# A change to a kernel

A Trainium2 kernel in raw Bass for eight cores. Each change is traced through the code before it is run; then its result is given, and at the end why.

## The inputs

From the reference program:

~~~python
D_MODEL = 1024
BATCH = 1
SEQ = 512
DEPTH = 1
CONV_GROUPS = 8
ATTN_HEADS = 8
HEAD_DIM = D_MODEL // (CONV_GROUPS + ATTN_HEADS)
CONV_WIDTH = CONV_GROUPS * HEAD_DIM
ATTN_WIDTH = ATTN_HEADS * HEAD_DIM
MIX_WIDTH = CONV_WIDTH + ATTN_WIDTH
IN_WIDTH = 3 * CONV_WIDTH + 3 * ATTN_WIDTH
CONV_K = 3
MOBA_BLOCK = 256
MOBA_TOPK = 3
ATTN_Q_CHUNK = 64
PEER_HEADS = 8
PEER_NKEYS = 128
PEER_N_EXPERTS = PEER_NKEYS * PEER_NKEYS
PEER_DKEY = 256
PEER_TOPK = 16
PEER_TOKEN_CHUNK = 128
NORM_EPS = 1e-6
NEG_INF = -1e30
kernel_name = "hybrid_conv_moba_peer_block"
_drawn_inputs = setup_inputs
def setup_inputs(seed: int = 0) -> dict:
    key = jax.random.key(seed)
    ks = jax.random.split(key, 16)
    D = D_MODEL
    def nrm(k, shape, scale):
        return jax.random.normal(k, shape, jnp.float32) * scale
    return {
        "x": nrm(ks[0], (BATCH, SEQ, D), 1.0),
        "c": nrm(ks[1], (BATCH, D), 1.0),
        "ada_w": nrm(ks[2], (DEPTH, D, 6 * D), 0.5 * D ** -0.5),
        "ada_b": nrm(ks[3], (DEPTH, 6 * D), 0.02),
        "mix_pre_gain": 1.0 + nrm(ks[4], (DEPTH, D), 0.02),
        "mix_post_gain": 1.0 + nrm(ks[5], (DEPTH, D), 0.02),
        "w_in": nrm(ks[6], (DEPTH, D, IN_WIDTH), D ** -0.5),
        "conv_w": nrm(ks[7], (DEPTH, CONV_K, CONV_WIDTH), CONV_K ** -0.5),
        "group_gain": 1.0 + nrm(ks[8], (DEPTH, MIX_WIDTH), 0.02),
        "w_out": nrm(ks[9], (DEPTH, MIX_WIDTH, D), MIX_WIDTH ** -0.5),
        "ffn_pre_gain": 1.0 + nrm(ks[10], (DEPTH, D), 0.02),
        "ffn_post_gain": 1.0 + nrm(ks[11], (DEPTH, D), 0.02),
        "peer_wq": nrm(ks[12], (DEPTH, D, PEER_HEADS * PEER_DKEY), D ** -0.5),
        "peer_keys": nrm(ks[13], (DEPTH, PEER_HEADS, 2, PEER_NKEYS, PEER_DKEY // 2), (PEER_DKEY // 2) ** -0.5),
        "peer_u": nrm(ks[14], (DEPTH, PEER_N_EXPERTS, D), D ** -0.5),
        "peer_v": nrm(ks[15], (DEPTH, PEER_N_EXPERTS, D), D ** -0.5),
    }
def setup_inputs(seed=0):
    import zlib
    import numpy as np
    out = dict(_drawn_inputs(seed))
    spreads = {}
    factors = {}
    for name, (base, spread) in spreads.items():
        noise = np.random.default_rng([zlib.crc32(name.encode()), seed]).standard_normal(out[name].shape)
        drawn = base * np.exp(spread * noise) if base else spread * noise
        out[name] = __import__('jax').numpy.asarray(drawn.astype(out[name].dtype))
    for name, factor in factors.items():
        out[name] = (out[name] * factor).astype(out[name].dtype)
    return out
~~~

## The kernel

This version passes the check below. Parts that the changes do not touch are left out, as marked.

~~~python
from contextlib import ExitStack
import numpy as np
import concourse.bass as bass
from concourse import mybir
from concourse.alu_op_type import AluOpType as ALU
ACT = mybir.ActivationFunctionType
F32 = mybir.dt.float32
F16 = mybir.dt.float16
BF16 = mybir.dt.bfloat16
U32 = mybir.dt.uint32
AX = mybir.AxisListType
CORES = 8
P = 128
D = 1024
T = 512
OWN = T // CORES
HALO = 2
KC = D // P
TT = T // P
BANK = 512
HD = 64
HEADS = 8
PAIRS = HEADS // 2
CONV = 512
HALF = D // 2
GROUPS = D // HD
PH = 8
PG = PH // 2
NK = 128
K16 = 16
EPS = 1e-6
NEG = -1e30
LOG_EXP_TABLES = 6
W_SCALE = 256.0
PG1, PG1P, PGG, PG2, PG2P, PB, PC, PL, NPAR = 0, 8, 16, 24, 32, 40, 88, 96, 97
SH1, SC1, GT1, SH2, SC2, GT2 = (8 * j for j in range(6))
SLOT = 2048
STREAM = ([("ada", SC1), ("ada", SH1), ("k", 0), ("v", 0), ("ada", SC1 + 2), ("ada", SH1 + 2),
# ... lines 39 to 41 left out
          + [("ada", SH2 + 2 * j) for j in range(4)] + [("wout", j) for j in (0, 2, 1, 3)]
          + [("wq", j) for j in (0, 4, 1, 5, 2, 6, 3, 7)] + [("ada", GT2 + 2 * j) for j in range(4)])
WIN_COL = {"gb": 0, "gc": 512, "hx": 1024, "q": 1536, "k": 2048, "v": 2560}
SLOT_AT = {s: n for n, s in enumerate(STREAM)}
RING = 12
ADA_SEEN = list(np.cumsum([2 * (kind == "ada") for kind, _ in STREAM]))
W_SEEN = list(np.cumsum([kind != "ada" for kind, _ in STREAM]))
RELEASED = [0, 1, 4, 5, 6, 7, 2, 3, 10, 11, 16, 17, 18, 19, 8, 21, 9, 22, 23, 12, 13, 24, 14, 15, 20, 28, 25, 29, 30,
            26, 27, 31] + list(range(32, len(STREAM)))
SLOT_OF, TURN_OF = list(range(RING)), [1] * RING
for n in range(RING, len(STREAM)):
    SLOT_OF.append(SLOT_OF[RELEASED[n - RING]])
    TURN_OF.append(TURN_OF[RELEASED[n - RING]] + 1)
LAST_USE = RELEASED[len(STREAM) - RING:]
BLOCKS = PG * K16
BATCH = 2
BATCHES = BLOCKS // BATCH
W_BUFS = 8 // BATCH
SPLIT = BLOCKS - BATCH
PQ_COLS = (slice(0, 2 * P), slice(2 * P, 4 * P), slice(4 * P, 8 * P))
PQ_HEADS = ((0,), (1,), (2, 3))
class Chain:
    def __init__(self, eng, sem):
        self.eng, self.sem, self.n = eng, sem, 0
    def mark(self, ins):
        self.n += 1
        ins.then_inc(self.sem, 1)
        return self.n
    def settle(self, n=None):
        self.eng.wait_ge(self.sem, self.n if n is None else n)
    def link(self, ins):
        self.mark(ins)
        self.settle()
def build(nc, xT, par, conv_row, mask_row, keys, stream, uv, out):
    with ExitStack() as ctx:
        def sb(name, shape, dt=F32):
            return ctx.enter_context(nc.sbuf_tensor(name, shape, dt))
        def sem(name):
            return ctx.enter_context(nc.semaphore(name))
        psum = ctx.enter_context(nc.psum_tensor("psum", [P, 8 * BANK], F32))
        def bank(b, n=1):
            return psum[:, BANK * b:BANK * (b + n)]
        ring = sb("ring", [P, RING, SLOT])
        hT = sb("hT", [P, KC, T])
# ... lines 86 to 89 left out
        rows = sb("rows", [P, 4, HALF])
        x_sb = sb("x_sb", [P, HALF])
        h2 = sb("h2", [P, HALF])
        tmp = sb("tmp", [P, HALF])
        silu_col = sb("silu_col", [P, KC])
        silu_c = sb("silu_c", [P, D])
        keys_sb = sb("keys_sb", [P, 2 * PH, NK])
        par_sb = sb("par_sb", [P, NPAR])
        mod = sb("mod", [P, 48])
# ... lines 99 to 103 left out
        ident = sb("ident", [P, P])
# ... lines 105 to 119 left out
        norm = sb("norm", [P, 3])
# ... lines 121 to 161 left out
        s_ada = sem("mod_column_ready")
        s_mod = sem("mod_ready")
# ... lines 164 to 199 left out
        s_row = sem("row_spread")
        s_rowev = sem("row_ready")
        s_half = sem("half_sums_ready")
        s_whole = sem("token_sums_ready")
        s_nrstd = sem("token_rstd_ready")
# ... lines 205 to 214 left out
        s_idx = sem("row_indices_ready")
        s_gate = sem("gate_exp_ready")
        s_gath = [sem(f"block_in{j}") for j in range(RING)]
        s_vrow = [sem(f"last_v_in{j}") for j in range(BATCH)]
        s_hidx = sem("half_row_indices_ready")
        s_dot = sem("dot_ready")
        s_gelu = sem("gelu_ready")
        s_wd = sem("weights_ready")
        s_vacc = sem("v_row_added")
        s_fin = sem("out_ready")
        s_out = sem("out_stored")
        s_dve = sem("dve_chain")
        s_act = sem("act_chain")
        s_pool = sem("pool_chain")
        def landed(eng, kind, j):
            n = SLOT_AT[(kind, j)]
            eng.wait_ge(s_slot[SLOT_OF[n]], 16 * TURN_OF[n])
            return ring[:, SLOT_OF[n], :]
        def low_part(w):
            return w[:, 0:SLOT // 2].bitcast(F16)
        def block(n):
            return ring[:, SLOT_OF[LAST_USE[n % RING]], :]
        def u_rows(eng, n):
            eng.wait_ge(s_gath[n % RING], 16 * (n // RING + 1))
            return block(n)[:, 0:D]
        def v_rows(eng, n):
            if n >= SPLIT:
                eng.wait_ge(s_vrow[n - SPLIT], 16)
            else:
                eng.wait_ge(s_gath[n % RING], 16 * (n // RING + 1))
            return block(n)[:, D:2 * D]
        KEY_BANK, VALUE_BANK, ATT_BANK, PROB_BANK = (4, 5, 6, 7), (0, 1, 2, 3), (0, 1, 2, 3), (0, 1, 2, 3)
        SILU_BANK, TAP_BANK, OWN_BANK = 1, (3, 4, 5), 6
        STAT_BANK, GBQ_BANK, QT_BANK, GC_BANK, HX_BANK, CONV_BANK, PV_BANK = 0, 4, 5, 6, 7, 4, 5
        YT_BANK, MIX_BANK, SUM_BANK, ROW_BANK, H2T_BANK, TWIN_BANK = (6, 7), 4, 5, (0, 1, 2, 3), 6, 0
        PQ_BANK, PQT_BANK, SCORE_BANK, V_BANK, LAST_SUM_BANK = (4, 7, 3), (2, 6, 2), (5, 4, 7, 2), 6, 5
        program = ctx.enter_context(nc.Block())
        @program.sync
        def _(sp):
            for j in range(KC // 2):
                sp.dma_start(hT[:, 2 * j:2 * j + 2, :], xT[:, 2 * j:2 * j + 2, :]).then_inc(s_x[j], 16)
            for n, (kind, j) in enumerate(STREAM):
                if n >= RING:
                    last = RELEASED[n - RING]
                    if STREAM[last][0] == "ada":
                        sp.wait_ge(s_ada, int(ADA_SEEN[last]))
                    else:
                        sp.wait_ge(s_wused, int(W_SEEN[last]))
                sp.dma_start(ring[:, SLOT_OF[n], :], stream[n]).then_inc(s_slot[SLOT_OF[n]], 16)
                if (kind, j) == ("ada", GT1 + 6):
                    sp.dma_start(keys_sb[:, :, :], keys).then_inc(s_keys, 16)
            sp.wait_ge(s_fin, 1)
            sp.dma_start(out[:, 0:HALF // 2], tmp[:, 0:HALF // 2]).then_inc(s_out, 16)
            sp.wait_ge(s_out, 32)
        @program.gpsimd
        def _(pool):
            ch = Chain(pool, s_pool)
            ch.link(pool.memset(ones[:, :], 1.0))
            ch.link(pool.memset(eps_sb[:, :], EPS))
            ch.link(pool.memset(q_blk[:, :, :], 0.0))
            ch.link(pool.memset(ident[:, :], 0.0))
            ch.link(pool.affine_select(out=ident[:, :], in_=ident[:, :], compare_op=ALU.not_equal, fill=1.0,
                                       base=0, pattern=[[-1, P]], channel_multiplier=1))
            for a in range(2):
                ch.link(pool.tensor_tensor(out=twins[:, OWN * a:OWN * a + OWN], in0=ident[:, 0:OWN],
                                           in1=ident[:, OWN:P], op=ALU.add))
            ch.link(pool.tensor_copy(twins_bf[:, :], twins[:, :]))
            pool.iota(iota16[:, :], pattern=[[1, K16]], base=0, channel_multiplier=0,
                      allow_small_or_imprecise_dtypes=True).then_inc(s_const, 1)
            ch.link(pool.memset(ones_bf[:, :], 1.0))
            ch.link(pool.memset(later[:, :], 0.0))
            ch.link(pool.affine_select(out=later[:, :], in_=later[:, :], compare_op=ALU.is_ge, fill=NEG,
                                       base=0, pattern=[[-1, OWN]], channel_multiplier=1))
            pool.tensor_copy(later_bf[:, :], later[:, :]).then_inc(s_later, 1)
            for n in range(BLOCKS):
                g, k = n // K16, n % K16
                if k % 8 == 0:
                    pool.wait_ge(s_idx, 2 * g + k // 8 + 1)
                if n < RING:
                    last = LAST_USE[n]
                    if STREAM[last][0] == "ada":
                        pool.wait_ge(s_ada, int(ADA_SEEN[last]))
                    else:
                        pool.wait_ge(s_wused, int(W_SEEN[last]))
                else:
                    pool.wait_ge(s_vacc, n - RING + 1)
                if n < SPLIT:
                    pool.indirect_dma_start(out=block(n), out_offset=None, in_=uv,
                                            in_offset=bass.IndirectOffsetOnAxis(ap=row_idx[:, g, k:k + 1], axis=0)
                                            ).then_inc(s_gath[n % RING], 16)
                else:
                    if n == SPLIT:
                        pool.wait_ge(s_hidx, 1)
                    pool.indirect_dma_start(
                        out=block(n)[:, 0:D], out_offset=None, in_=uv_half,
                        in_offset=bass.IndirectOffsetOnAxis(ap=half_idx[:, 0, n - SPLIT:n - SPLIT + 1], axis=0)
                    ).then_inc(s_gath[n % RING], 16)
            for j in range(BATCH):
                pool.indirect_dma_start(
                    out=block(SPLIT + j)[:, D:2 * D], out_offset=None, in_=uv_half,
                    in_offset=bass.IndirectOffsetOnAxis(ap=half_idx[:, 1, j:j + 1], axis=0)
                ).then_inc(s_vrow[j], 16)
        @program.scalar
        def _(act):
            ch = Chain(act, s_act)
            tmp_sq = h2[:, :]
            def log_exp_tables():
                act.add_instruction(mybir.InstLoadActFuncSet(
                    name=nc.get_next_instruction_name(), engine=mybir.EngineType.Activation, ins=[], outs=[],
                    act_func_set_id=LOG_EXP_TABLES))
            def inverse_root(dst, src, width, part=slice(0, P)):
                ch.link(act.activation(dst, src, ACT.Ln, bias=eps_sb[part, :], scale=1.0 / width))
                return act.activation(dst, dst, ACT.Exp, scale=-0.5)
            act.dma_start(par_sb[:, :], par).then_inc(s_par, 16)
            act.dma_start(taps_row.rearrange("p t n -> p (t n)"), conv_row).then_inc(s_conv_in, 16)
            act.dma_start(mask_sb[:, :], mask_row).then_inc(s_mask, 16)
            act.wait_ge(s_par, 16)
            act.activation(silu_col[:, :], par_sb[:, PC:PC + KC], ACT.Silu).then_inc(s_silu, 1)
            log_exp_tables()
            for kc in range(KC):
# ... lines 335 to 349 left out
            def modulate(kc):
                act.wait_ge(s_hmod, kc // 2 + 1)
                act.wait_ge(s_h32, kc + 1)
                scaled, shift = sq[:, kc % 2, :], mod[:, SH1 + kc:SH1 + kc + 1]
                act.activation(h_hi[:, kc, :], scaled, ACT.Identity, bias=shift).then_inc(s_hhi, 1)
                act.activation(h_own[:, kc, :], scaled[:, 0:OWN + HALO], ACT.Identity, bias=shift).then_inc(s_hown, 1)
            def weight_high(kind, half):
                act.activation(w_hi[kind][:, half, :], landed(act, kind, half), ACT.Copy, scale=W_SCALE
                               ).then_inc(s_whi, 1)
# ... lines 359 to 368 left out
            act.wait_ge(s_mask, 16)
            act.activation(mask_bf[:, :], mask_sb[:, :], ACT.Copy).then_inc(s_maskbf, 1)
            act.wait_ge(s_wused, 3)
            for j in range(TT):
                act.activation(kT[:, j, :], bank(KEY_BANK[j]), ACT.Copy, scale=1.0 / W_SCALE).then_inc(s_kT, 1)
            act.wait_ge(s_wused, 4)
            for j in range(TT):
                act.activation(v_tok[:, j, :], bank(VALUE_BANK[j]), ACT.Copy, scale=1.0 / W_SCALE).then_inc(s_v, 1)
            act.wait_ge(s_wused, 8)
            act.activation(gbq_sb[OWN:P, :], bank(GBQ_BANK)[OWN:P, :], ACT.Copy, scale=HD ** -0.5).then_inc(s_gbq, 1)
            act.activation(gbq_sb[0:OWN, :], bank(GBQ_BANK)[0:OWN, :], ACT.Copy).then_inc(s_gbq, 1)
            act.wait_ge(s_qtr, 1)
            q_t = bank(QT_BANK).rearrange("p (h t) -> p h t", t=P)
            act.activation(q_blk[0:HD, :, 0:OWN], q_t[0:HD, :, OWN:P], ACT.Copy).then_inc(s_qblk, 1)
            act.activation(q_blk[HD:P, :, OWN:P], q_t[HD:P, :, OWN:P], ACT.Copy).then_inc(s_qblk, 1)
            for hp in range(PAIRS):
                act.wait_ge(s_nmax, hp + 1)
                act.activation(probs[:, hp, :], bank(ATT_BANK[hp]), ACT.Exp, bias=negmax[:, hp:hp + 1],
                               accum_out=psums[:, hp:hp + 1]).then_inc(s_exp, 1)
            act.wait_ge(s_wused, 10)
            act.activation(gc_sb[0:OWN + HALO, :], bank(GC_BANK)[0:OWN + HALO, :], ACT.Copy).then_inc(s_gc, 1)
            for hp in range(PAIRS):
                act.wait_ge(s_ptr, hp + 1)
                act.activation(probsT[:, hp, :], bank(PROB_BANK[hp]), ACT.Copy).then_inc(s_pT, 1)
            act.wait_ge(s_gss, 1)
            inverse_root(gsum[0:OWN, :], gsum[0:OWN, :], HD, slice(0, OWN)).then_inc(s_grstd, 1)
            act.wait_ge(s_pv, 1)
            act.activation(y_sq[OWN:P, :], bank(PV_BANK)[OWN:P, :], ACT.Square).then_inc(s_ya, 1)
            act.wait_ge(s_gss, 2)
            inverse_root(gsum[OWN:P, :], gsum[OWN:P, :], HD, slice(OWN, P)).then_inc(s_grstd, 1)
            def modulation_row(r):
                act.wait_ge(s_row, r + 1)
                act.activation(rows[:, r, :], bank(ROW_BANK[r]), ACT.Copy).then_inc(s_rowev, 1)
            def token_norm(r, src, sum_bank):
                act.activation(tmp_sq, src, ACT.Square, accum_out=norm[:, r:r + 1]).then_inc(s_half, 1)
                act.wait_ge(s_whole, r + 1)
                inverse_root(norm[:, r:r + 1], bank(sum_bank)[:, 0:1], D).then_inc(s_nrstd, 1)
            modulation_row(0)
            modulation_row(1)
# ... lines 408 to 414 left out
            for j, cols in enumerate(PQ_COLS):
# ... lines 416 to 418 left out
                else:
                    act.wait_ge(s_wused, 16 + 4 * j)
                act.activation(pq[:, cols], bank(PQ_BANK[j])[:, 0:n], ACT.Copy).then_inc(s_pq, 1)
                act.wait_ge(s_pqtr, j + 1)
                act.activation(pqT[:, cols], bank(PQT_BANK[j])[:, 0:n], ACT.Copy).then_inc(s_pqT, 1)
            def gate_exp(g):
                act.wait_ge(s_idx, 2 * g + 2)
                act.activation(gate[:, g, :], best_v[:, g, :], ACT.Exp, bias=neg_best[:, g:g + 1],
                               accum_out=gate_sum[:, g:g + 1]).then_inc(s_gate, 1)
            gate_exp(0)
            modulation_row(3)
            gate_exp(1)
            for b in range(BATCHES):
                g, k = b * BATCH // K16, b * BATCH % K16
                if k == 0 and 1 <= g < PG - 1:
                    gate_exp(g + 1)
                act.wait_ge(s_dot, (b + 1) * BATCH)
                act.activation(gelu[:, g, k:k + BATCH], dots[:, g, k:k + BATCH], ACT.Gelu_apprx_tanh
                               ).then_inc(s_gelu, 1)
            log_exp_tables()
            act.wait_ge(s_vacc, BLOCKS)
            token_norm(2, bank(V_BANK), LAST_SUM_BANK)
            act.wait_ge(s_fin, 2)
            act.dma_start(out[:, HALF // 2:HALF], tmp[:, HALF // 2:HALF]).then_inc(s_out, 16)
        @program.vector
        def _(dve):
            ch = Chain(dve, s_dve)
            def ada_slot(first, silu=silu_c[:, :]):
                w = landed(dve, "ada", first)
                for j in range(2):
                    col = first + j
                    dve.tensor_tensor_reduce(out=w[:, D * j:D * j + D], in0=w[:, D * j:D * j + D],
                                             in1=silu, scale=1.0, scalar=0.0, op0=ALU.mult, op1=ALU.add,
                                             accum_out=mod[:, col:col + 1]).then_inc(s_ada, 1)
            def add_bias(col, n=8):
                dve.wait_ge(s_ada, int(ADA_SEEN[SLOT_AT[("ada", col + n - 2)]]))
                return dve.tensor_tensor(mod[:, col:col + n], mod[:, col:col + n], par_sb[:, PB + col:PB + col + n],
                                         ALU.add)
            def scale_of(col, gain, n=8):
                return dve.scalar_tensor_tensor(out=mod[:, col:col + n], in0=mod[:, col:col + n], scalar=1.0,
                                                in1=par_sb[:, gain:gain + n], op0=ALU.add, op1=ALU.mult)
            def gate_of(col, gain):
                return dve.tensor_tensor(mod[:, col:col + 8], mod[:, col:col + 8], par_sb[:, gain:gain + 8], ALU.mult)
            sq_sum = h2[:, :]
            for kc in range(1, KC):
                dve.wait_ge(s_sq, kc + 1)
                if kc > 1:
                    dve.wait_ge(s_sqsum, kc - 1)
                dve.tensor_tensor(sq_sum, sq[:, 0, :] if kc == 1 else sq_sum, sq[:, kc % 2, :], ALU.add
                                  ).then_inc(s_sqsum, 1)
            def scale_h(kc):
                if kc >= 2:
                    dve.wait_ge(s_hown, kc - 1)
                    dve.wait_ge(s_hlo, kc - 1)
                dve.scalar_tensor_tensor(out=sq[:, kc % 2, :], in0=hT[:, kc, :], scalar=mod[:, SC1 + kc:SC1 + kc + 1],
                                         in1=rstd[:, :], op0=ALU.mult, op1=ALU.mult).then_inc(s_h32, 1)
            def low_of_h(kc):
                dve.wait_ge(s_hhi, kc + 1)
                dve.scalar_tensor_tensor(out=h_lo[:, kc, :], in0=sq[:, kc % 2, :],
                                         scalar=mod[:, SH1 + kc:SH1 + kc + 1], in1=h_hi[:, kc, :],
                                         op0=ALU.add, op1=ALU.subtract).then_inc(s_hlo, 1)
            def weight_low(kind, half, done):
                w = landed(dve, kind, half)
                dve.wait_ge(s_whi, 2 * half + (1 if kind == "k" else 2))
                dve.scalar_tensor_tensor(out=low_part(w), in0=w, scalar=W_SCALE, in1=w_hi[kind][:, half, :],
                                         op0=ALU.mult, op1=ALU.subtract).then_inc(done, 1)
            dve.wait_ge(s_par, 16)
            dve.wait_ge(s_spread, 1)
            for j in range(4):
# ... lines 488 to 493 left out
                ada_slot(SH1 + 2 * j, silu)
                add_bias(SH1 + 2 * j, 2).then_inc(s_hmod, 1)
                if j == 0:
                    dve.wait_ge(s_rstd, 1)
# ... lines 498 to 500 left out
                if j == 0:
                    dve.tensor_copy(silu_c[:, :], bank(SILU_BANK, 2)).then_inc(s_siluc, 1)
                low_of_h(2 * j)
                if j == 0:
# ... lines 505 to 514 left out
            ch.link(add_bias(GT1))
            gate_of(GT1, PG1P).then_inc(s_mod, 1)
            for j in range(4):
                ada_slot(SC2 + 2 * j)
            ch.link(add_bias(SC2))
            scale_of(SC2, PG2).then_inc(s_mod, 1)
            for hp in range(PAIRS):
                dve.wait_ge(s_score, hp + 1)
# ... lines 523 to 541 left out
            ada_slot(SH2 + 6)
            add_bias(SH2).then_inc(s_mod, 1)
            def transposed(a):
                dve.wait_ge(s_ytr, a + 1)
                half = slice(KC // 2 * a, KC // 2 * a + KC // 2)
                dve.tensor_tensor(yT[:, half, :], bank(YT_BANK[a])[:, 0:PAIRS * OWN].rearrange("p (k t) -> p k t", t=OWN),
                                  par_sb[:, PGG:PGG + KC][:, half].unsqueeze(2).to_broadcast([P, KC // 2, OWN]),
                                  ALU.mult).then_inc(s_yT, 1)
            dve.wait_ge(s_conv, 1)
            dve.wait_ge(s_gbq, 2)
            ch.link(dve.tensor_tensor(y[0:OWN, :], bank(CONV_BANK)[0:OWN, :], gbq_sb[0:OWN, :], ALU.mult))
            def group_sums(part):
                dve.tensor_reduce(gsum[part, :], y_sq[part, :].rearrange("p (g d) -> p g d", d=HD), AX.X, ALU.add
                                  ).then_inc(s_gss, 1)
            def group_scaled(part, src):
                dve.tensor_tensor(y[part, :].rearrange("p (g d) -> p g d", d=HD),
                                  src.rearrange("p (g d) -> p g d", d=HD),
                                  gsum[part, :].unsqueeze(2).to_broadcast([OWN, GROUPS // 2, HD]), ALU.mult
                                  ).then_inc(s_y, 1)
# ... lines 561 to 570 left out
            transposed(1)
            dve.wait_ge(s_rowev, 1)
            dve.wait_ge(s_own, 2)
            dve.wait_ge(s_half, 1)
            ch.link(dve.tensor_tensor(tmp[:, :], bank(MIX_BANK), rows[:, 0, :], ALU.mult))
            dve.wait_ge(s_nrstd, 1)
            dve.scalar_tensor_tensor(out=x_sb[:, :], in0=tmp[:, :], scalar=norm[:, 0:1], in1=x_sb[:, :],
                                     op0=ALU.mult, op1=ALU.add).then_inc(s_x1, 1)
            dve.wait_ge(s_rowev, 2)
            dve.wait_ge(s_x1, 1)
            ch.link(dve.tensor_tensor(tmp[:, :], x_sb[:, :], rows[:, 1, :], ALU.mult))
            dve.wait_ge(s_nrstd, 2)
            dve.wait_ge(s_row, 3)
            dve.scalar_tensor_tensor(out=h2[:, :], in0=tmp[:, :], scalar=norm[:, 1:2], in1=bank(ROW_BANK[2]),
                                     op0=ALU.mult, op1=ALU.add).then_inc(s_h2, 1)
            def top8(units, r):
                part = slice(8 * r, 8 * r + 8)
                def step(put, seen=None):
                    marks = []
                    for n, (vals, idx, src, left) in enumerate(units):
                        if seen is not None:
                            ch.settle(seen[n])
                        marks.append(ch.mark(put(vals, idx, left if r else src, src, left)))
                    return marks
# ... lines 595 to 601 left out
            def key_round(g, r):
                src = bank(SCORE_BANK[g])[:, 0:2 * NK]
                top8([(top_v[:, p, :], top_i[:, p, :], src[:, NK * p:NK * p + NK], work[:, p, :])
                      for p in range(2)], r)
            def add_first_scores():
                dve.tensor_copy(top_f[:, :, 0:8], top_i[:, :, 0:8])
                ch.link(dve.tensor_tensor(cand8.rearrange("p (a b) -> p a b", a=8),
                                          top_v[:, 0, 0:8].unsqueeze(2).to_broadcast([P, 8, 8]),
                                          top_v[:, 1, 0:8].unsqueeze(1).to_broadcast([P, 8, 8]), ALU.add))
            def add_scores():
                dve.tensor_copy(top_f[:, :, 8:K16], top_i[:, :, 8:K16])
                ch.link(dve.tensor_tensor(cand.rearrange("p (a b) -> p a b", a=K16),
                                          top_v[:, 0, :].unsqueeze(2).to_broadcast([P, K16, K16]),
                                          top_v[:, 1, :].unsqueeze(1).to_broadcast([P, K16, K16]), ALU.add))
            def expert_round(g, r):
                part, width, here, bits = (slice(0, 8), 8, cand8, 3) if r == 0 else (slice(8, K16), K16, cand, 4)
                top8([(best_v[:, g, :], best_p[:, :], here, cand2)], r)
                if r == 0:
                    dve.tensor_scalar(neg_best[:, g:g + 1], best_v[:, g, 0:1], -1.0, None, ALU.mult)
                dve.tensor_scalar(rank[:, 0, part], best_p[:, part], bits, None, ALU.logical_shift_right)
                ch.link(dve.tensor_scalar(rank[:, 1, part], best_p[:, part], width - 1, None, ALU.bitwise_and))
                hits = hot[:, 0:16 * width].rearrange("p (h k a) -> p h k a", h=2, a=width)
                ch.link(dve.tensor_tensor(hits, rank[:, :, part].unsqueeze(3).to_broadcast([P, 2, 8, width]),
                                          iota16[:, 0:width].unsqueeze(1).unsqueeze(1).to_broadcast([P, 2, 8, width]),
                                          ALU.is_equal))
                ch.link(dve.tensor_tensor(hits, hits, top_f[:, :, 0:width].unsqueeze(2).to_broadcast([P, 2, 8, width]),
                                          ALU.mult))
                ch.link(dve.tensor_reduce(sel[:, :, part], hits, AX.X, ALU.add))
                dve.scalar_tensor_tensor(out=row_idx[:, g, part], in0=sel[:, 0, part], scalar=float(NK),
                                         in1=sel[:, 1, part], op0=ALU.mult, op1=ALU.add).then_inc(s_idx, 1)
            def split_last_rows():
                dve.wait_ge(s_idx, 2 * PG)
                ch.link(dve.tensor_copy(half_f[:, :], row_idx[:, PG - 1, K16 - BATCH:K16]))
                dve.tensor_scalar(half_idx[:, 0, :], half_f[:, :], 2.0, None, ALU.mult)
                dve.tensor_scalar(half_idx[:, 1, :], half_f[:, :], 2.0, 1.0, ALU.mult, ALU.add).then_inc(s_hidx, 1)
            def gates(g):
                dve.wait_ge(s_gate, g + 1)
                ch.link(dve.reciprocal(gate_sum[:, g:g + 1], gate_sum[:, g:g + 1]))
                ch.link(dve.tensor_scalar(gate[:, g, :], gate[:, g, :], gate_sum[:, g:g + 1], None, ALU.mult))
            def dot_batch(b):
                dve.wait_ge(s_twin, 2)
                for n in range(BATCH * b, BATCH * b + BATCH):
                    w = u_rows(dve, n)
                    dve.tensor_tensor_reduce(out=w, in0=w, in1=bank(TWIN_BANK, 2), scale=1.0, scalar=0.0, op0=ALU.mult,
                                             op1=ALU.add, accum_out=dots[:, n // K16, n % K16:n % K16 + 1]
                                             ).then_inc(s_dot, 1)
            def weigh_batch(b):
                g, k = b * BATCH // K16, b * BATCH % K16
                part = slice(k, k + BATCH)
                dve.wait_ge(s_gelu, b + 1)
                ch.link(dve.tensor_tensor(w_row[:, g, part], gelu[:, g, part], gate[:, g, part], ALU.mult))
                if b >= W_BUFS:
                    dve.wait_ge(s_vacc, (b - W_BUFS + 1) * BATCH)
                dve.tensor_tensor(w_diag[:, b % W_BUFS, :, :], twins[:, 0:OWN].unsqueeze(1).to_broadcast([P, BATCH, OWN]),
                                  w_row[:, g, part].unsqueeze(2).to_broadcast([P, BATCH, OWN]), ALU.mult
                                  ).then_inc(s_wd, 1)
            def choose(g):
                dve.wait_ge(s_ps, g + 1)
                key_round(g, 0)
                add_first_scores()
                expert_round(g, 0)
                key_round(g, 1)
                add_scores()
                expert_round(g, 1)
            choose(0)
            for j in range(4):
                ada_slot(GT2 + 2 * j)
            ch.link(add_bias(GT2))
            gate_of(GT2, PG2P).then_inc(s_mod, 1)
            choose(1)
            for b in range(BATCHES):
                g, step = b * BATCH // K16, b % (K16 // BATCH)
                if step == 0:
                    gates(g)
                dot_batch(b)
                weigh_batch(b)
                later_g = g + 2
                if later_g < PG:
# ... lines 680 to 683 left out
                    elif step == 2:
                        expert_round(later_g, 0)
                    elif step == 4:
                        key_round(later_g, 1)
                        add_scores()
                    elif step == 6:
                        expert_round(later_g, 1)
                        if later_g == PG - 1:
                            split_last_rows()
            dve.wait_ge(s_rowev, 3)
            dve.wait_ge(s_half, 3)
            ch.link(dve.tensor_tensor(tmp[:, :], bank(V_BANK), rows[:, 3, :], ALU.mult))
            dve.wait_ge(s_nrstd, 3)
            for a in range(2):
                part = slice(HALF // 2 * a, HALF // 2 * a + HALF // 2)
                dve.scalar_tensor_tensor(out=tmp[:, part], in0=tmp[:, part], scalar=norm[:, 2:3], in1=x_sb[:, part],
                                         op0=ALU.mult, op1=ALU.add).then_inc(s_fin, 1)
        @program.tensor
        def _(pe):
            def project(kind, dst, lhs, kcs=range(KC)):
                for kc in kcs:
                    half, k = kc // 4, kc % 4
                    w = landed(pe, kind, half)
                    ins = pe.matmul(dst, lhs(kc), w[:, BANK * k:BANK * k + BANK], start=(kc == 0), stop=(kc == KC - 1))
                    if k == 3:
                        ins.then_inc(s_wused, 1)
            def project_half(first, second, half, dst, lhs, ks=range(4)):
                w = [landed(pe, kind, j) for kind, j in (first, second)]
                for k in ks:
                    kc = 4 * half + k
                    for a in range(2):
                        ins = pe.matmul(dst[OWN * a:OWN * a + OWN, :], lhs(kc), w[a][:, BANK * k:BANK * k + BANK],
                                        start=(kc == 0), stop=(kc == KC - 1))
                        if k == 3:
                            ins.then_inc(s_wused, 1)
            def spread_row(r, col):
                for j in range(KC // 2):
                    for a in range(2):
                        c = col + KC // 2 * a + j
                        ins = pe.matmul(bank(ROW_BANK[r])[OWN * a:OWN * a + OWN, P * j:P * j + P],
                                        mod[:, c:c + 1].to_broadcast([P, OWN]), ident[:, :], start=True, stop=True)
                ins.then_inc(s_row, 1)
            def keep_busy(times, spare=7):
                for _ in range(times):
                    pe.matmul(bank(spare)[:, 0:P], ident[:, :], ident[:, :], start=True, stop=True)
            def add_halves(r, sum_bank):
                pe.wait_ge(s_half, r + 1)
                pe.matmul(bank(sum_bank)[:, 0:1], twins[:, :], norm[:, r:r + 1], start=True, stop=True
                          ).then_inc(s_whole, 1)
# ... lines 733 to 743 left out
            pe.wait_ge(s_sqsum, KC - 1)
            pe.matmul(bank(STAT_BANK), ones[:, :], h2[:, :], start=True, stop=True).then_inc(s_stat, 1)
            for kc in range(KC):
                pe.wait_ge(s_x[kc // 2], 16)
# ... lines 748 to 761 left out
                def keys_part(w, h, start=False, stop=False):
                    for j in range(TT):
                        ins = pe.matmul(bank(KEY_BANK[j]), w[:, BANK * k + P * j:BANK * k + P * j + P], h[:, kc, :],
                                        start=start, stop=stop)
                    return ins
                def values_part(h, w, start=False, stop=False):
                    for j in range(TT):
                        ins = pe.matmul(bank(VALUE_BANK[j]), h[:, kc, P * j:P * j + P],
                                        w[:, BANK * k:BANK * k + BANK], start=start, stop=stop)
                    return ins
# ... lines 772 to 790 left out
            def gc(kcs):
                project("gc", bank(GC_BANK)[0:OWN + HALO, :], lambda kc: h_own[:, kc, :], kcs)
# ... lines 793 to 802 left out
            for hp in range(PAIRS):
                pe.matmul(bank(ATT_BANK[hp]), q_blk[:, hp, :], kT[:, hp, :], start=True, stop=False)
                pe.matmul(bank(ATT_BANK[hp]), ones_bf[:, :], mask_bf[:, :], start=False, stop=False)
                pe.matmul(bank(ATT_BANK[hp])[:, HALO:HALO + OWN], twins_bf[0:OWN, :], later_bf[:, :], start=False,
                          stop=True).then_inc(s_score, 1)
            gc(range(3, KC))
            project("hx", bank(HX_BANK)[0:OWN + HALO, :], lambda kc: h_own[:, kc, :])
# ... lines 810 to 820 left out
            def transpose_heads(a):
                part = slice(OWN * a, OWN * a + OWN)
                for j in range(KC // 2):
                    ins = pe.transpose(bank(YT_BANK[a])[:, OWN * j:OWN * j + OWN], y[part, P * j:P * j + P],
                                       ident[part, part])
                ins.then_inc(s_ytr, 1)
            def mix(half):
                pe.wait_ge(s_yT, half + 1)
                project_half(("wout", half), ("wout", 2 + half), half, bank(MIX_BANK), lambda kc: yT[:, kc, :])
# ... lines 830 to 836 left out
            ins.then_inc(s_pv, 1)
            pe.wait_ge(s_mod, 2)
            spread_row(0, GT1)
            pe.wait_ge(s_y, 1)
# ... lines 841 to 846 left out
            add_halves(0, SUM_BANK)
            pe.wait_ge(s_mod, 3)
            spread_row(2, SH2)
            add_halves(1, SUM_BANK)
# ... lines 851 to 854 left out
            def twin_rows(a):
                part = slice(OWN * a, OWN * a + OWN)
                pe.matmul(bank(TWIN_BANK + a), twins[part, :], h2[part, :], start=True, stop=True).then_inc(s_twin, 1)
            def expert_queries(part):
                cols = PQ_COLS[part]
# ... lines 860 to 870 left out
            def transpose_queries(part):
                cols = PQ_COLS[part]
                pe.wait_ge(s_pq, part + 1)
                for at in range(cols.start, cols.stop, P):
                    ins = pe.transpose(bank(PQT_BANK[part])[:, at - cols.start:at - cols.start + P], pq[:, at:at + P],
                                       ident[:, :])
                ins.then_inc(s_pqtr, 1)
            def expert_scores(part):
                pe.wait_ge(s_pqT, part + 1)
                for g in PQ_HEADS[part]:
                    for p in range(2):
                        for hh in range(2):
                            at = P * (2 * g + p) + OWN * hh
                            ins = pe.matmul(bank(SCORE_BANK[g])[OWN * hh:OWN * hh + OWN, NK * p:NK * p + NK],
                                            pqT[:, at:at + OWN], keys_sb[:, 2 * (PG * hh + g) + p, :],
                                            start=True, stop=True)
                    ins.then_inc(s_ps, 1)
            pe.wait_ge(s_h2T, 1)
            pe.wait_ge(s_rowev, 2)
            pe.wait_ge(s_keys, 16)
            expert_queries(0)
            transpose_queries(0)
            expert_scores(0)
            twin_rows(0)
            twin_rows(1)
            expert_queries(1)
            transpose_queries(1)
            expert_scores(1)
            expert_queries(2)
            transpose_queries(2)
            expert_scores(2)
            pe.wait_ge(s_mod, 4)
            spread_row(3, GT2)
            for n in range(BLOCKS):
                if n % BATCH == 0:
                    pe.wait_ge(s_wd, n // BATCH + 1)
                w = v_rows(pe, n)
                for a in range(2):
                    ins = pe.matmul(bank(V_BANK)[OWN * a:OWN * a + OWN, :], w_diag[:, n // BATCH % W_BUFS, n % BATCH, :],
                                    w[:, BANK * a:BANK * a + BANK], start=(n == 0), stop=(n == BLOCKS - 1))
                ins.then_inc(s_vacc, 1)
                if n % BATCH == BATCH - 1 and BLOCKS - 12 <= n < BLOCKS - 1:
                    keep_busy(7)
            add_halves(2, LAST_SUM_BANK)
def slots(w, cols):
    w = w[:, cols:cols + 512].reshape(2, 4, P, 512)
    return w.transpose(0, 2, 1, 3).reshape(2, P, SLOT)
def columns(vec):
    return vec.reshape(-1, P).T
def kernel(**inputs):
    import concourse.bacc as bacc
    from concourse.bass_utils import run_bass_kernel_spmd as run
    i = {k: np.asarray(a) for k, a in inputs.items()}
    ada = i["ada_w"][0].T.reshape(48, P, D)
    stream = np.empty((len(STREAM), P, SLOT), np.float32)
    for n, (kind, j) in enumerate(STREAM):
        if kind == "ada":
            stream[n] = ada[j:j + 2].transpose(1, 0, 2).reshape(P, SLOT)
        else:
            w, col = ((i["w_out"][0], 512 * (j // 2)) if kind == "wout" else
                      (i["peer_wq"][0], 512 * (j // 2)) if kind == "wq" else (i["w_in"][0], WIN_COL[kind]))
            stream[n] = slots(w, col)[j % 2]
    x = i["x"][0]
    par = np.concatenate([columns(i[n][0]) for n in (
        "mix_pre_gain", "mix_post_gain", "group_gain", "ffn_pre_gain", "ffn_post_gain", "ada_b")]
        + [columns(i["c"])], axis=1)
    shared = {
        "conv_row": np.ascontiguousarray(i["conv_w"][0].reshape(1, 3 * CONV)),
        "keys": np.ascontiguousarray(i["peer_keys"][0].reshape(2 * PH, NK, P).transpose(2, 0, 1)),
        "stream": stream,
        "uv": np.concatenate([i["peer_u"][0], i["peer_v"][0]], axis=1),
    }
    maps = []
    for core in range(CORES):
        order = (OWN * core - HALO + np.arange(T)) % T
        own = OWN * core + np.arange(OWN)
        mask_row = np.where(order > own[-1], NEG, 0.0).astype(np.float32).reshape(1, T)
        there = np.ones((P, 1), np.float32)
        there[0:HALO, 0] = order[0:HALO] < OWN * core
        maps.append({
            "xT": np.ascontiguousarray(x[order].T.reshape(KC, P, T).transpose(1, 0, 2)),
            "par": np.concatenate([par, there], axis=1),
            "conv_row": shared["conv_row"],
            "mask_row": mask_row,
            **{n: shared[n] for n in ("keys", "stream", "uv")},
        })
    nc = bacc.Bacc("TRN2", target_bir_lowering=False, num_devices=1)
    args = [nc.dram_tensor(name, a.shape, mybir.dt.from_np(a.dtype), kind="ExternalInput").ap()
            for name, a in maps[0].items()]
    out = nc.dram_tensor("out", (P, HALF), F32, kind="ExternalOutput").ap()
    build(nc, *args, out)
    r = run(nc, maps, core_ids=list(range(CORES)))
    halves = np.stack([r.results[core]["out"] for core in range(CORES)]).reshape(CORES, 2, OWN, HALF)
    return np.ascontiguousarray(halves.transpose(0, 2, 1, 3)).reshape(1, T, D)
~~~

## The check

Each version is built for the chip and then run in the instruction-level simulator with its race detector on. The run must end, and the outputs must be finite and agree with the reference within bounds. A version can fail by a data race, a semaphore race, a deadlock, NaN or inf, wrong values, a read of memory that it has not written, or a refusal by the build. The simulator fills memory that was never written with NaN and refuses most reads of bytes that still belong to an earlier tile.

## Change 1, to the kernel above

~~~diff
--- before.py
+++ after.py
@@ -23,6 +23,7 @@
 PAIRS = HEADS // 2
 CONV = 512
 HALF = D // 2
+MID = HALF // 2
 GROUPS = D // HD
 PH = 8
 PG = PH // 2
@@ -48,11 +49,12 @@
 W_SEEN = list(np.cumsum([kind != "ada" for kind, _ in STREAM]))
 RELEASED = [0, 1, 4, 5, 6, 7, 2, 3, 10, 11, 16, 17, 18, 19, 8, 21, 9, 22, 23, 12, 13, 24, 14, 15, 20, 28, 25, 29, 30,
             26, 27, 31] + list(range(32, len(STREAM)))
+STREAMED = len(STREAM) - 1
 SLOT_OF, TURN_OF = list(range(RING)), [1] * RING
-for n in range(RING, len(STREAM)):
+for n in range(RING, STREAMED):
     SLOT_OF.append(SLOT_OF[RELEASED[n - RING]])
     TURN_OF.append(TURN_OF[RELEASED[n - RING]] + 1)
-LAST_USE = RELEASED[len(STREAM) - RING:]
+LAST_USE = RELEASED[STREAMED - RING:STREAMED]
 BLOCKS = PG * K16
 BATCH = 2
 BATCHES = BLOCKS // BATCH
@@ -72,7 +74,7 @@
     def link(self, ins):
         self.mark(ins)
         self.settle()
-def build(nc, xT, par, conv_row, mask_row, keys, stream, uv, out):
+def build(nc, xT, par, conv_row, mask_row, keys, stream, last_gate, uv, out):
     with ExitStack() as ctx:
         def sb(name, shape, dt=F32):
             return ctx.enter_context(nc.sbuf_tensor(name, shape, dt))
@@ -221,7 +223,11 @@
         s_gelu = sem("gelu_ready")
         s_wd = sem("weights_ready")
         s_vacc = sem("v_row_added")
-        s_fin = sem("out_ready")
+        s_gate_in = [sem(f"last_gate_in{j}") for j in range(2)]
+        s_lrow = sem("last_gate_spread")
+        s_scaled = sem("last_sums_scaled")
+        s_vgate = sem("gated_sums_ready")
+        s_first, s_low, s_fin = (sem(f"out_ready_{n}") for n in ("first", "low", "last"))
         s_out = sem("out_stored")
         s_dve = sem("dve_chain")
         s_act = sem("act_chain")
@@ -253,7 +259,7 @@
         def _(sp):
             for j in range(KC // 2):
                 sp.dma_start(hT[:, 2 * j:2 * j + 2, :], xT[:, 2 * j:2 * j + 2, :]).then_inc(s_x[j], 16)
-            for n, (kind, j) in enumerate(STREAM):
+            for n, (kind, j) in enumerate(STREAM[:STREAMED]):
                 if n >= RING:
                     last = RELEASED[n - RING]
                     if STREAM[last][0] == "ada":
@@ -263,9 +269,11 @@
                 sp.dma_start(ring[:, SLOT_OF[n], :], stream[n]).then_inc(s_slot[SLOT_OF[n]], 16)
                 if (kind, j) == ("ada", GT1 + 6):
                     sp.dma_start(keys_sb[:, :, :], keys).then_inc(s_keys, 16)
+            sp.wait_ge(s_first, 1)
+            sp.dma_start(out[:, 0:MID], tmp[:, 0:MID]).then_inc(s_out, 16)
             sp.wait_ge(s_fin, 1)
-            sp.dma_start(out[:, 0:HALF // 2], tmp[:, 0:HALF // 2]).then_inc(s_out, 16)
-            sp.wait_ge(s_out, 32)
+            sp.dma_start(out[OWN:P, MID:HALF], tmp[OWN:P, MID:HALF]).then_inc(s_out, 16)
+            sp.wait_ge(s_out, 48)
         @program.gpsimd
         def _(pool):
             ch = Chain(pool, s_pool)
@@ -314,6 +322,15 @@
                     out=block(SPLIT + j)[:, D:2 * D], out_offset=None, in_=uv_half,
                     in_offset=bass.IndirectOffsetOnAxis(ap=half_idx[:, 1, j:j + 1], axis=0)
                 ).then_inc(s_vrow[j], 16)
+            pool.wait_ge(s_vacc, BLOCKS - RING + 1)
+            for j in range(2):
+                pool.dma_start(block(BLOCKS)[:, D * j:D * j + D], last_gate[j]).then_inc(s_gate_in[j], 16)
+            low, right = slice(0, OWN), slice(MID, HALF)
+            pool.wait_ge(s_vgate, 1)
+            pool.wait_ge(s_nrstd, 3)
+            ch.link(pool.tensor_scalar(tmp[low, right], tmp[low, right], norm[low, 2:3], None, ALU.mult))
+            pool.tensor_tensor(out=tmp[low, right], in0=tmp[low, right], in1=x_sb[low, right], op=ALU.add
+                               ).then_inc(s_low, 1)
         @program.scalar
         def _(act):
             ch = Chain(act, s_act)
@@ -426,7 +443,9 @@
                 act.activation(gate[:, g, :], best_v[:, g, :], ACT.Exp, bias=neg_best[:, g:g + 1],
                                accum_out=gate_sum[:, g:g + 1]).then_inc(s_gate, 1)
             gate_exp(0)
-            modulation_row(3)
+            act.wait_ge(s_row, 4)
+            act.activation(rows[:, 3, 0:MID], bank(ROW_BANK[3])[:, 0:MID], ACT.Copy).then_inc(s_rowev, 1)
+            act.activation(rows[0:OWN, 3, MID:HALF], bank(ROW_BANK[3])[0:OWN, MID:HALF], ACT.Copy).then_inc(s_rowev, 1)
             gate_exp(1)
             for b in range(BATCHES):
                 g, k = b * BATCH // K16, b * BATCH % K16
@@ -438,8 +457,11 @@
             log_exp_tables()
             act.wait_ge(s_vacc, BLOCKS)
             token_norm(2, bank(V_BANK), LAST_SUM_BANK)
-            act.wait_ge(s_fin, 2)
-            act.dma_start(out[:, HALF // 2:HALF], tmp[:, HALF // 2:HALF]).then_inc(s_out, 16)
+            act.wait_ge(s_nrstd, 3)
+            act.activation(tmp_sq[OWN:P, MID:HALF], bank(V_BANK)[OWN:P, MID:HALF], ACT.Copy, scale=norm[OWN:P, 2:3]
+                           ).then_inc(s_scaled, 1)
+            act.wait_ge(s_low, 1)
+            act.dma_start(out[0:OWN, MID:HALF], tmp[0:OWN, MID:HALF]).then_inc(s_out, 16)
         @program.vector
         def _(dve):
             ch = Chain(dve, s_dve)
@@ -457,8 +479,8 @@
             def scale_of(col, gain, n=8):
                 return dve.scalar_tensor_tensor(out=mod[:, col:col + n], in0=mod[:, col:col + n], scalar=1.0,
                                                 in1=par_sb[:, gain:gain + n], op0=ALU.add, op1=ALU.mult)
-            def gate_of(col, gain):
-                return dve.tensor_tensor(mod[:, col:col + 8], mod[:, col:col + 8], par_sb[:, gain:gain + 8], ALU.mult)
+            def gate_of(col, gain, n=8):
+                return dve.tensor_tensor(mod[:, col:col + n], mod[:, col:col + n], par_sb[:, gain:gain + n], ALU.mult)
             sq_sum = h2[:, :]
             for kc in range(1, KC):
                 dve.wait_ge(s_sq, kc + 1)
@@ -664,10 +686,10 @@
                 add_scores()
                 expert_round(g, 1)
             choose(0)
-            for j in range(4):
+            for j in range(3):
                 ada_slot(GT2 + 2 * j)
-            ch.link(add_bias(GT2))
-            gate_of(GT2, PG2P).then_inc(s_mod, 1)
+            ch.link(add_bias(GT2, 6))
+            gate_of(GT2, PG2P, 6).then_inc(s_mod, 1)
             choose(1)
             for b in range(BATCHES):
                 g, step = b * BATCH // K16, b % (K16 // BATCH)
@@ -690,14 +712,32 @@
                         expert_round(later_g, 1)
                         if later_g == PG - 1:
                             split_last_rows()
-            dve.wait_ge(s_rowev, 3)
-            dve.wait_ge(s_half, 3)
-            ch.link(dve.tensor_tensor(tmp[:, :], bank(V_BANK), rows[:, 3, :], ALU.mult))
+            def last_gate_column(j):
+                w, col = block(BLOCKS)[:, D * j:D * j + D], GT2 + 6 + j
+                dve.wait_ge(s_gate_in[j], 16)
+                dve.tensor_tensor_reduce(out=w, in0=w, in1=silu_c[:, :], scale=1.0, scalar=0.0, op0=ALU.mult,
+                                         op1=ALU.add, accum_out=mod[:, col:col + 1]).then_inc(s_ada, 1)
+                dve.wait_ge(s_ada, int(ADA_SEEN[-1]) - 1 + j)
+                dve.scalar_tensor_tensor(out=mod[:, col:col + 1], in0=mod[:, col:col + 1],
+                                         scalar=par_sb[:, PB + col:PB + col + 1],
+                                         in1=par_sb[:, PG2P + 6 + j:PG2P + 7 + j], op0=ALU.add, op1=ALU.mult
+                                         ).then_inc(s_mod, 1)
+            low, high, left, right = slice(0, OWN), slice(OWN, P), slice(0, MID), slice(MID, HALF)
+            dve.wait_ge(s_vacc, BLOCKS)
+            dve.wait_ge(s_rowev, 4)
+            dve.tensor_tensor(tmp[low, right], bank(V_BANK)[low, right], rows[low, 3, right], ALU.mult
+                              ).then_inc(s_vgate, 1)
+            dve.tensor_tensor(tmp[:, left], bank(V_BANK)[:, left], rows[:, 3, left], ALU.mult).then_inc(s_vgate, 1)
+            last_gate_column(0)
+            last_gate_column(1)
             dve.wait_ge(s_nrstd, 3)
-            for a in range(2):
-                part = slice(HALF // 2 * a, HALF // 2 * a + HALF // 2)
-                dve.scalar_tensor_tensor(out=tmp[:, part], in0=tmp[:, part], scalar=norm[:, 2:3], in1=x_sb[:, part],
-                                         op0=ALU.mult, op1=ALU.add).then_inc(s_fin, 1)
+            dve.wait_ge(s_vgate, 2)
+            dve.scalar_tensor_tensor(out=tmp[:, left], in0=tmp[:, left], scalar=norm[:, 2:3], in1=x_sb[:, left],
+                                     op0=ALU.mult, op1=ALU.add).then_inc(s_first, 1)
+            dve.wait_ge(s_scaled, 1)
+            dve.wait_ge(s_lrow, 2)
+            ch.link(dve.tensor_tensor(tmp[high, right], bank(ROW_BANK[3])[high, right], h2[high, right], ALU.mult))
+            dve.tensor_tensor(tmp[high, right], tmp[high, right], x_sb[high, right], ALU.add).then_inc(s_fin, 1)
         @program.tensor
         def _(pe):
             def project(kind, dst, lhs, kcs=range(KC)):
@@ -716,9 +756,11 @@
                                         start=(kc == 0), stop=(kc == KC - 1))
                         if k == 3:
                             ins.then_inc(s_wused, 1)
-            def spread_row(r, col):
+            def spread_row(r, col, n=KC):
                 for j in range(KC // 2):
                     for a in range(2):
+                        if KC // 2 * a + j >= n:
+                            continue
                         c = col + KC // 2 * a + j
                         ins = pe.matmul(bank(ROW_BANK[r])[OWN * a:OWN * a + OWN, P * j:P * j + P],
                                         mod[:, c:c + 1].to_broadcast([P, OWN]), ident[:, :], start=True, stop=True)
@@ -900,7 +942,7 @@
             transpose_queries(2)
             expert_scores(2)
             pe.wait_ge(s_mod, 4)
-            spread_row(3, GT2)
+            spread_row(3, GT2, 6)
             for n in range(BLOCKS):
                 if n % BATCH == 0:
                     pe.wait_ge(s_wd, n // BATCH + 1)
@@ -912,6 +954,11 @@
                 if n % BATCH == BATCH - 1 and BLOCKS - 12 <= n < BLOCKS - 1:
                     keep_busy(7)
             add_halves(2, LAST_SUM_BANK)
+            for j in range(2):
+                pe.wait_ge(s_mod, 5 + j)
+                at, c = MID + P * j, GT2 + 6 + j
+                pe.matmul(bank(ROW_BANK[3])[OWN:P, at:at + P], mod[:, c:c + 1].to_broadcast([P, OWN]), ident[:, :],
+                          start=True, stop=True).then_inc(s_lrow, 1)
 def slots(w, cols):
     w = w[:, cols:cols + 512].reshape(2, 4, P, 512)
     return w.transpose(0, 2, 1, 3).reshape(2, P, SLOT)
@@ -937,7 +984,8 @@
     shared = {
         "conv_row": np.ascontiguousarray(i["conv_w"][0].reshape(1, 3 * CONV)),
         "keys": np.ascontiguousarray(i["peer_keys"][0].reshape(2 * PH, NK, P).transpose(2, 0, 1)),
-        "stream": stream,
+        "stream": np.ascontiguousarray(stream[:STREAMED]),
+        "last_gate": np.ascontiguousarray(ada[GT2 + 6:GT2 + 8]),
         "uv": np.concatenate([i["peer_u"][0], i["peer_v"][0]], axis=1),
     }
     maps = []
@@ -952,7 +1000,7 @@
             "par": np.concatenate([par, there], axis=1),
             "conv_row": shared["conv_row"],
             "mask_row": mask_row,
-            **{n: shared[n] for n in ("keys", "stream", "uv")},
+            **{n: shared[n] for n in ("keys", "stream", "last_gate", "uv")},
         })
     nc = bacc.Bacc("TRN2", target_bir_lowering=False, num_devices=1)
     args = [nc.dram_tensor(name, a.shape, mybir.dt.from_np(a.dtype), kind="ExternalInput").ap()
~~~

### Trace

1. The hunks, in order.
   - Constants: `MID` = 256, and `STREAMED` = len − 1, which changes `SLOT_OF` and `LAST_USE`.
   - `build` gains `last_gate`. New semaphores are `s_gate_in[2]`, `s_lrow`, `s_scaled`, `s_vgate`, `s_first` and `s_low`.
   - SP streams one slot less, stores two pieces of `out` and waits `s_out` 48.
   - Pool loads the last gate into `block(BLOCKS)` and finishes `tmp[low, right]`.
   - Scalar evacuates row 3 in two pieces, writes scaled sums into `h2[high, right]` and stores one piece.
   - Vector handles six GT2 columns early and two late, and has a new tail on `V_BANK` (6) and `ROW_BANK[3]` (3).
   - PE: `spread_row` gains `n`, and two late matmuls go into bank 3.
   - Host: `stream` is trimmed and `last_gate` is added.

2. Slots. The stream has 24 ada, 12 projection, 4 wout and 8 wq entries, which is 48; `RELEASED` is 32 + 16 = 48. `STREAMED` = 47 and `LAST_USE = RELEASED[35:47]` = 35..46. The first 35 releases are exactly {0..34}, so 35..46 are the twelve live loads and their slots are distinct. Does anything index `SLOT_OF[47]`? Only `landed` for ("ada", 46) would. `ada_slot` now runs for 40, 42 and 44, and `add_bias(GT2, 6)` looks up `ADA_SEEN[SLOT_AT[("ada", 44)]]` = 46. No access out of range results.

3. Gather guards. n=0 waits for slot 35 (wout), `W_SEEN` 16. n=1..8 take wq with 17..24. n=9..11 take ada with 42, 44 and 46, all of which Vector reaches before `choose(1)`. `expert_queries` is partly left out, so its printed callers are all that can be used here. The later waits on `s_vacc` are unchanged.

4. The late load. `block(BLOCKS)` is 64 % 12 = 4, last used by gather 52. `pool.wait_ge(s_vacc, BLOCKS - RING + 1)` is 53, reached when both matmuls of row 52 have completed. The u half was read and rewritten by Vector's dot, and that precedes it through `s_dot`, `s_gelu` and `s_wd`. Rows 62 and 63 use blocks 2 and 3. Each piece `last_gate[j]` is [128, 1024] and has its own semaphore. The waits for the final rows were issued earlier, so Pool's wait on 53 cannot hold back PE. Closed by that wait.

5. Column arithmetic. `s_ada` has 46 from the stream, then 47 and 48; `int(ADA_SEEN[-1]) - 1 + j` is 47 and 48. The bias column is 40 + 46 = 86 (then 87), below `PC` = 88; the gain is 38 and 39. `(mod + bias) * gain` equals what `add_bias` and `gate_of` compute. `s_mod` goes 4, 5, 6, always from Vector in sequence, and PE waits 4, 5, 6. The values agree.

6. Bank 3. `spread_row(3, GT2, 6)` skips a=1 with j=2 and 3, so high partitions at columns 256..511 are not written. The last matmul is j=3, a=0, which carries `s_row`. Scalar reads [:, 0:256] and [0:64, 256:512], all written. `s_rowev` becomes 3 and 4, and Vector waits 4. The late matmuls write [64:128, 256:384] and [64:128, 384:512]. Could they meet Scalar's read? PE waits `s_mod` 5, which Vector raises only after `s_rowev` 4. `first_mm` clears only bits of the high quadrants, and no accumulation is open there. Ordered.

7. Operands of the tail. Pool touches only `tmp`, `norm` and `x_sb`, all SBUF. Vector's last product has one PSUM input (bank 3) and one SBUF input (`h2`), and `s_scaled` and `s_lrow` 2 precede it. Scalar writes `h2[high, right]` after `s_nrstd` 3, past its own Square. The stores cover left, low right and high right, each after `s_first`, `s_low` or `s_fin`; 3 × 16 = 48. These hold.

8. Host. The dictionary order is xT, par, conv_row, mask_row, keys, stream, last_gate, uv, matching `build`. `ada[46:48]` is (2, 128, 1024). The names agree.

9. `V_BANK`, bank 6. Before the change Vector's tail had `dve.wait_ge(s_half, 3)` before `dve.tensor_tensor(tmp[:, :], bank(V_BANK), rows[:, 3, :], ALU.mult)`. `s_half` 3 is raised by Scalar's `act.activation(tmp_sq, src, ACT.Square, accum_out=norm[:, r:r + 1]).then_inc(s_half, 1)`, whose `src` is `bank(V_BANK)`. The change removes that wait and puts `dve.wait_ge(s_vacc, BLOCKS)` in its place. What now orders the two readers? Scalar waits `s_vacc` 64 and starts the Square over all 128 partitions and 512 columns of bank 6. Vector waits the same `s_vacc` 64 and `s_rowev` 4, which was reached long before, then reads `bank(V_BANK)[low, right]` and `bank(V_BANK)[:, left]`. Neither waits on the other: Scalar's next waits are `s_whole` 3 and `s_nrstd` 3, both fed through the Square, PE and Scalar itself, while Vector first waits for `s_nrstd` after both reads. Vector does finish other work before the tail, but its last dots and weights precede `s_vacc` 64, so both engines can be released at the same increment.

10. Do two reads matter? The Trainium skill's page on PSUM says that two different engines on one bank and 32-partition quadrant at once raise a collision, ScalarE read against VectorE read included, with wrong data for the readers, and even when the columns are disjoint. Low partitions are quadrants 0 and 1, and the left product covers all four, so the Square overlaps both. The unchanged code shows the same care: before reading `MIX_BANK` Vector waits `s_half` 1, while its next product from `x_sb` in SBUF has no such wait against the second Square.

11. A second place: Scalar's scaled Copy reads `bank(V_BANK)[OWN:P, MID:HALF]` after `s_nrstd` 3, with no wait on `s_vgate` 2, so it too is unordered with Vector's left product in quadrants 2 and 3. That overlap depends on timing; the one in step 9 starts from a shared semaphore value.

12. Weighing. Slots, counts, columns, host order and the new load all close. The fault is the removed `s_half` 3 wait, leaving Scalar's Square and Vector's products unordered on bank 6, first met at `s_vacc` 64. The data would otherwise be right. The remaining doubt is whether the detector reports two reads of a bank. The forecast is a PSUM bank conflict, reported as a data race.

Verdict before the run: it fails with a data race (chance of passing: 9 in 100).

### Result

The version failed with a data race.

~~~text
PsumBankConflict: PSUM bank conflict (core 0): DVE READ(psum) and the earlier Activation READ(psum) both use PSUM bank 6, partitions 0-31, and nothing orders them: the earlier instruction is Activation instruction #120 and engine DVE is only synchronized with Activation instructions through #119.
Prior Instruction I-688 : ACT Activation wait:S[v_row_added]>=64 out=[dt.float32@h2_set:[[512, 128], [1, 512]], dt.float32@norm_set+2:[[3, 128], [1, 1]]] in=[dt.float32@psum_set+3072:[[4096, 128], [1, 512]], 0, 1, 0] func=ActivationFunctionType.Square  update:S[half_sums_ready]++1
Current Instruction I-1515 : DVE TensorTensor wait:S[row_ready]>=4 out=[dt.float32@tmp_set+256:[[512, 64], [1, 256]]] in=[dt.float32@psum_set+3328:[[4096, 64], [1, 256]], dt.float32@rows_set+1792:[[2048, 64], [1, 256]]] op=AluOpType.mult  update:S[gated_sums_ready]++1
~~~

## Trying a fix

Step 9 found it: Activation #120 (I-688, the Square) and DVE I-1515 both read bank 6 after `s_vacc` 64. `s_half` 3 must release Vector, as before the change. Step 11's Copy reads the same bank, so it needs `s_vgate` 2.

~~~diff
--- before.py
+++ after.py
@@ -459,4 +459,5 @@
             token_norm(2, bank(V_BANK), LAST_SUM_BANK)
             act.wait_ge(s_nrstd, 3)
+            act.wait_ge(s_vgate, 2)
             act.activation(tmp_sq[OWN:P, MID:HALF], bank(V_BANK)[OWN:P, MID:HALF], ACT.Copy, scale=norm[OWN:P, 2:3]
                            ).then_inc(s_scaled, 1)
@@ -724,5 +725,5 @@
                                          ).then_inc(s_mod, 1)
             low, high, left, right = slice(0, OWN), slice(OWN, P), slice(0, MID), slice(MID, HALF)
-            dve.wait_ge(s_vacc, BLOCKS)
+            dve.wait_ge(s_half, 3)
             dve.wait_ge(s_rowev, 4)
             dve.tensor_tensor(tmp[low, right], bank(V_BANK)[low, right], rows[low, 3, right], ALU.mult
~~~

The three uses of bank 6 become a chain: Square, Vector's two products, scaled Copy. `s_half` 3 also implies `s_vacc` 64. No cycle arises, since both products need only `s_half` 3 and `s_rowev` 4, and the Copy comes before Vector's wait on `s_scaled`. Counts are unchanged. The remaining risk is a fault hidden in the Pool tail, the late gate load or the bank 3 matmuls; their printed waits close, so a pass is likely. Chance of passing: 88 in 100.

The patched version passed the check.

The run confirms that the patched version passes; it was not run on a chip. The patch cures the fault and gives up the overlap of the Square, Vector's two products and the scaled Copy. No run tested the `s_vgate` hunk alone. "`s_half` 3 must release Vector" is too strong: `act.wait_ge(s_vgate, 2)` ahead of the Square would also order all three. `last_gate_column(0)` could stand before Vector's wait.

## Why change 1 failed

The rule comes from the Trainium skill's PSUM page, and the run shows that the checker enforces it: two engines may not touch one bank and 32-partition quadrant at once, read against read included. Before the change `dve.wait_ge(s_half, 3)` kept Vector behind the Square. The page measures such an overlap on trn2 as an error status with mostly wrong data for the readers.

The trace in hindsight. The forecast was right. Steps 9 and 10 decided it. The counts recheck: 48 stream entries, `LAST_USE` 35 to 46, `W_SEEN` 16 to 24, index 4 for `block(64)`, `s_ada` 47 and 48, and 3 × 16 = 48 on `s_out`.

Step 3 leans on `expert_queries`, partly left out, and says so. Step 2's count of the stream entries leans on the left-out lines 39 to 41, and step 10's remark on `MIX_BANK` on left-out Scalar lines, without saying so. The result settles step 12's doubt: the checker does report two reads. Step 11's second pair was real in the code and likely next. The patched version closes it with `act.wait_ge(s_vgate, 2)`.

To carry over. When a change removes or replaces a wait ahead of a PSUM access, look for another engine's access to the same bank and quadrant, reads included, that the old wait ordered: a wait with no data purpose may be the only thing keeping Scalar and Vector apart.
